# A change to a kernel

A Trainium2 kernel in Tile. Each change is traced through the code before it is run; then its result is given, and at the end why.

## The inputs

From the reference program:

~~~python
D_MODEL = 1024
BATCH = 1
SEQ = 2048
DEPTH = 1
GRID_W = 64
MIX_WIDTH = 2 * D_MODEL
HG_WIDTH = MIX_WIDTH // 2
HG_HEAD_DIM = 128
HG_HEADS = HG_WIDTH // HG_HEAD_DIM
HG_CHUNK = 32
NA_WIDTH = MIX_WIDTH - HG_WIDTH
NA_HEAD_DIM = 64
NA_HEADS = NA_WIDTH // NA_HEAD_DIM
NA_ROWS_MAX = 8
NA_KC = 16
NA_SPAN = 2 * NA_KC
IN_COLS = 5 * HG_WIDTH + 4 * NA_WIDTH
ADA_COLS = 3 * D_MODEL
DEEPNORM_ALPHA = (2 * DEPTH) ** 0.25
DEEPNORM_BETA = (8 * DEPTH) ** -0.25
LN_EPS = 1e-5
RMS_EPS = 1e-6
kernel_name = "hymba_hgrn2_natten_deepnorm_encoder"
_drawn_inputs = setup_inputs
def setup_inputs(seed: int = 0) -> dict:
    key = jax.random.key(seed)
    ks = jax.random.split(key, 12)
    f32 = jnp.float32
    x = jax.random.normal(ks[0], (BATCH, SEQ, D_MODEL), f32)
    c = jax.random.normal(ks[1], (BATCH, D_MODEL), f32)
    ada_w = jax.random.normal(ks[2], (DEPTH, D_MODEL, ADA_COLS), f32) * D_MODEL ** -0.5
    ada_b = jax.random.normal(ks[3], (DEPTH, ADA_COLS), f32) * 0.02
    w_in = jax.random.normal(ks[4], (DEPTH, D_MODEL, IN_COLS), f32) * D_MODEL ** -0.5
    lb_logits = jax.random.normal(ks[5], (2, DEPTH, HG_WIDTH), f32)
    hg_norm_g = 1.0 + 0.02 * jax.random.normal(ks[6], (DEPTH, HG_HEAD_DIM), f32)
    rpb = jax.random.normal(ks[7], (DEPTH, NA_HEADS, 2 * NA_ROWS_MAX - 1, 2 * NA_KC - 1), f32) * 0.1
    w_out = jax.random.normal(ks[8], (DEPTH, MIX_WIDTH, D_MODEL), f32) * (MIX_WIDTH ** -0.5 * DEEPNORM_BETA)
    ln_g = 1.0 + 0.02 * jax.random.normal(ks[9], (DEPTH, D_MODEL), f32)
    ln_b = 0.02 * jax.random.normal(ks[10], (DEPTH, D_MODEL), f32)
    return {"x": x, "c": c, "ada_w": ada_w, "ada_b": ada_b, "w_in": w_in, "lb_logits": lb_logits,
            "hg_norm_g": hg_norm_g, "rpb": rpb, "w_out": w_out, "ln_g": ln_g, "ln_b": ln_b}
def setup_inputs(seed=0):
    import zlib
    import numpy as np
    out = dict(_drawn_inputs(seed))
    spreads = {}
    factors = {'ada_b': 4.584, 'hg_norm_g': 68.912, 'rpb': 62.222, 'ln_g': 22.032, 'ln_b': 23.242}
    for name, (base, spread) in spreads.items():
        noise = np.random.default_rng([zlib.crc32(name.encode()), seed]).standard_normal(out[name].shape)
        drawn = base * np.exp(spread * noise) if base else spread * noise
        out[name] = __import__('jax').numpy.asarray(drawn.astype(out[name].dtype))
    for name, factor in factors.items():
        out[name] = (out[name] * factor).astype(out[name].dtype)
    return out
~~~

## The kernel

This version passes the check below. Parts that the changes do not touch are left out, as marked.

~~~python
import math
from contextlib import ExitStack, contextmanager
from itertools import chain
import concourse.bass as bass
import concourse.tile as tile
from concourse import mybir
from concourse.masks import make_identity
from concourse._compat import with_exitstack
F32 = mybir.dt.float32
F32R = mybir.dt.float32r
U32 = mybir.dt.uint32
AF = mybir.ActivationFunctionType
ALU = mybir.AluOpType
PSUM = bass.MemoryType.PSUM
D = 1024
SEQ = 2048
P = 128
KT = D // P
HALF = 1024
GRP = 512
NHEAD = 8
NPAIR = 8
GW = 64
BIG = -1.0e30
ECAP = 1.0e18
ALPHA = 2.0 ** 0.25
LN_EPS = 1e-5
PRI = 1500
RMS_EPS = 1e-6
KS = (0, 8, 24, 32)
WR = 4
AHEAD = 10
@with_exitstack
def body(ctx: ExitStack, tc: tile.TileContext, t):
    nc = tc.nc
    dve, act, pool, pe = nc.vector, nc.scalar, nc.gpsimd, nc.tensor
    dma = nc.sync.dma_start
    x, out = t["x"], t["out"]
    cp = ctx.enter_context(tc.tile_pool(name="cp", bufs=1))
    pp = ctx.enter_context(tc.tile_pool(name="pp", bufs=2, space=PSUM))
    main = ctx.enter_context(ExitStack())
    hp = main.enter_context(tc.tile_pool(name="hp", bufs=1))
    wp = main.enter_context(tc.tile_pool(name="wp", bufs=2))
    sh = main.enter_context(tc.tile_pool(name="sh", bufs=2))
    cur = {}
    @contextmanager
    def psum_phase(name, psb, pmap={}):
        with tc.tile_pool(name="p" + name, bufs=1, space=PSUM, reuse_waits="tile") as q:
            cur.update(psum=q, ps=psb, map=pmap)
            yield
    @contextmanager
    def phase(name, bufs, smap={}):
        with tc.tile_pool(name=name, bufs=1, reuse_waits="tile") as p:
            cur.update(pool=p, bufs=bufs, smap=smap)
            yield
    def dram(name, shape, dt=F32):
        if name in t:
            return t[name]
        return nc.dram_tensor(name, shape, dt, kind="Internal").ap()
# ... lines 60 to 75 left out
    def nm(s):
        cnt[0] += 1
        return f"{s}_{cnt[0]}"
    def tl(tag, dt=F32, shape=None):
        if tag in cur["smap"]:
            tag = cur["smap"][tag]
            return sh.tile([P, 512], dt, tag=tag, name=nm(tag), bufs=SH[tag])
        return cur["pool"].tile([P, 512] if shape is None else shape, dt, tag=tag, name=nm(tag), bufs=cur["bufs"].get(tag, 1))
    def short(dt=F32):
        return tl("s", dt)
    def ps(tag="mx"):
        if tag == "pj":
            return pp.tile([P, 512], F32, tag=tag, name=nm("pj"))
        tag = cur["map"].get(tag, tag)
        return cur["psum"].tile([P, 512], F32, tag=tag, name=nm("ps"), bufs=cur["ps"][tag])
    act.preload_act_table_set("natural_log_exp_and_others")
    ident = cp.tile([P, P], F32, name="ident")
    make_identity(nc, ident)
    ones = cp.tile([P, P], F32R, name="ones")
    pool.memset(ones.bitcast(F32), 1.0)
    eps_ln = cp.tile([P, 1], F32, name="eps_ln")
    pool.memset(eps_ln, LN_EPS)
    eps_rms = cp.tile([P, 1], F32, name="eps_rms")
    pool.memset(eps_rms, RMS_EPS)
    adab = cp.tile([P, 24], F32, name="adab")
    adab1 = cp.tile([P, KT], F32, name="adab1")
    shift = cp.tile([P, KT], F32, name="shift")
    scale1 = cp.tile([P, KT], F32, name="scale1")
    gatec = cp.tile([P, KT], F32, name="gatec")
    mod = {}
    def pinned(ins):
        return tc.keep_in_program_order(ins)
    def mod_silu():
        c8, r = (cp.tile([P, KT], F32, name=n) for n in ("c8", "c8r"))
# ... lines 110 to 118 left out
        for i in range(2):
            pc = ps("pt")
            pe.matmul(pc, ones.bitcast(F32), diag[:, i * 512:(i + 1) * 512], start=True, stop=True)
            act.activation(mod["c"][:, i * 512:(i + 1) * 512], pc, AF.Copy)
    def mod_load(k):
        mod["w", k] = tl("ada", shape=[P, 2 * D])
        dma(mod["w", k], t["ada_m"][k])
    def mod_sum(k):
        for s, (dst, bias) in enumerate(((shift, adab), (scale1, adab1))):
            w, c = mod["w", k][:, s * D:(s + 1) * D], slice(k, k + 1)
            dve.tensor_tensor_reduce(w, w, mod["c"], scale=1.0, scalar=bias[:, c], op0=ALU.mult, op1=ALU.add, accum_out=dst[:, c])
    gsum = cp.tile([P, KT], F32, name="gsum")
    def gate_load(m):
        if m == 0:
            mod["h"] = [short(), short()]
            for i in range(2):
                dma(mod["h"][i], c_d[i * 512:(i + 1) * 512].rearrange("(o n) -> o n", o=1).to_broadcast([P, 512]))
        mod[m] = [tl("x"), tl("x")]
        for i in range(2):
            dma(mod[m][i], t["ada_g"][m][:, i * 512:(i + 1) * 512])
    def gate_sum(m):
        at = adab[:, 16 + m:17 + m]
        for i, dst in enumerate((gsum[:, m:m + 1], gatec[:, m:m + 1])):
            w = mod[m][i]
            pinned(dve.tensor_tensor_reduce(w, w, mod["h"][i], scale=1.0, scalar=at, op0=ALU.mult, op1=ALU.add, accum_out=dst))
            at = dst
        if m == KT - 1:
            dma(gate_d.rearrange("m p -> p m"), gatec)
    def rstd_of(dst, var):
        n = dst.shape[1]
        v = cp.tile([P, n], F32, tag=f"rs_v{n}", name=nm("v"), bufs=2)
        dve.tensor_scalar(v, var, 1.0, LN_EPS, op0=ALU.mult, op1=ALU.add)
        l = cp.tile([P, n], F32, tag=f"rs_l{n}", name=nm("l"), bufs=2)
        act.activation(l, v, AF.Ln)
        act.activation(dst, l, AF.Exp, scale=-0.5)
        dve.tensor_mul(l, dst, dst)
        dve.tensor_mul(l, l, v)
        dve.tensor_scalar(l, l, -0.5, 1.5, op0=ALU.mult, op1=ALU.add)
        dve.tensor_mul(dst, dst, l)
    def x_load(g, rows=range(4)):
        xs = []
        for i in rows:
            xt = [tl("x"), tl("x")]
            r0 = g * GRP + i * P
            for a in range(2):
                dma(xt[a], x[r0:r0 + P, a * 512:(a + 1) * 512])
            xs.append(xt)
        return xs
    def x_stat(mv, xs, i, pin=lambda x: x):
        st = cp.tile([P, 2, 6], F32, tag="bnst", name=nm("bnst"), bufs=4)
        for a in range(2):
            pin(dve.bn_stats(st[:, a, :], xs[i][a]))
        dve.bn_aggr(mv[:, i, :], st)
    def x_rates(mv):
        r = cp.tile([P, 4], F32, tag="xr", name=nm("xr"), bufs=2)
        rstd_of(r, mv[:, :, 1])
        b = cp.tile([P, 4], F32, tag="xb", name=nm("xb"), bufs=2)
        dve.scalar_tensor_tensor(b, mv[:, :, 0], -1.0, r, op0=ALU.mult, op1=ALU.mult)
        return mv, r, b
    def x_mv():
        return cp.tile([P, 4, 2], F32, tag="xmv", name=nm("xmv"), bufs=2)
    def x_stats(xs, pin=lambda x: x):
        mv = x_mv()
        for i in range(4):
            x_stat(mv, xs, i, pin)
        return x_rates(mv)
    def x_scale(xs, how, a, on_act=2, rows=range(4)):
        mv, r, b = how
        for i in rows:
            if i < on_act:
                act.activation(xs[i][a], xs[i][a], AF.Identity, scale=r[:, i:i + 1], bias=b[:, i:i + 1])
            else:
                dve.tensor_scalar(xs[i][a], xs[i][a], mv[:, i, 0:1], r[:, i:i + 1], op0=ALU.subtract, op1=ALU.mult)
    def h_turn(xs, k):
        pt = ps("pt")
        for i in range(4):
            pe.transpose(pt[:, i * P:(i + 1) * P], xs[i][k // 4][:, (k % 4) * P:(k % 4 + 1) * P], ident)
        return pt
    def h_high(pt, k, hi, early=False):
        tmp = short()
        act.activation(tmp, pt, AF.Identity, scale=scale1[:, k:k + 1], bias=shift[:, k:k + 1])
        if early:
            act.activation(hi, tmp, AF.Copy)
        else:
            dve.tensor_copy(hi, tmp)
        return tmp
    def h_piece(xs, k, hi, lo):
        tmp = h_high(h_turn(xs, k), k, hi)
        dve.tensor_tensor(lo, tmp, hi, op=ALU.subtract)
    hts = {}
    def h_alloc():
        for g in range(2):
            for k in range(KT):
                for s in range(2):
                    hts[g, k, s] = hp.tile([P, GRP], F32R, tag=f"h{g}_{k}_{s}", name=nm("h"))
    def load_split(src, nb, alloc=None, pri=PRI, raws=None):
        his, los = [], []
        with tc.high_priority(offset=pri):
            for i in range(nb):
                raw = raws() if raws else wp.tile([P, 512], F32, tag="wraw", name=nm("wr"), bufs=WR)
# ... lines 219 to 221 left out
                else:
                    hi = wp.tile([P, 512], F32R, tag="whi", name=nm("wh"), bufs=4)
                    lo = wp.tile([P, 512], F32R, tag="wlo", name=nm("wl"), bufs=4)
# ... lines 225 to 229 left out
    def proj_mm(pz, his, los, g, k):
        wh = his[k // 4][:, (k % 4) * P:(k % 4 + 1) * P]
        wl = los[k // 4][:, (k % 4) * P:(k % 4 + 1) * P]
        for n, (a, b) in enumerate(((wh, hts[g, k, 0]), (wh, hts[g, k, 1]), (wl, hts[g, k, 0]))):
            pe.matmul(pz, a, b, start=(k == 0 and n == 0), stop=(k == KT - 1 and n == 2))
    def vproj(src, dst, half, feed=None, fine=False):
        his, los = feed.take(4) if feed else load_split(lambda i: src[:, i * 512:(i + 1) * 512], 4)
        for t2 in range(2):
            pzs = [ps("pj"), ps("pj")]
            for k in range(KT):
                wh, wl = (w[k // 2][:, (k % 2) * 256:(k % 2 + 1) * 256] for w in (his, los))
                for tp in range(2):
                    for i in range(2):
                        g, o = divmod(((t2 * 2 + tp) * 2 + i) * P, GRP)
                        hh, hl = (hts[g, k, s][:, o:o + P] for s in range(2))
                        for n, (a, b) in enumerate(((hh, wh), (hh, wl), (hl, wh))):
                            pe.matmul(pzs[tp][:, i * 256:(i + 1) * 256], a, b, start=(k == 0 and n == 0 and i == 0), stop=(k == KT - 1 and n == 2), skip_group_check=True)
                if k % 2:
                    if k == KT - 1:
# ... lines 249 to 258 left out
    lbt = cp.tile([P, 16], F32, name="lbt")
    l1m = cp.tile([P, 16], F32, name="l1m")
    lg = cp.tile([P, 16], F32, name="lbl")
    def lower_bounds():
        pinned(dve.tensor_tensor(lbt, lg, lg, op=ALU.subtract))
        act.activation(lbt, lbt, AF.Exp)
        dve.reciprocal(lg, lbt)
        dve.tensor_mul(lbt, lbt, lg)
        dve.tensor_tensor(lbt, lbt, lbt, op=ALU.subtract)
        dve.tensor_scalar(l1m, lbt, -1.0, 1.0, op0=ALU.mult, op1=ALU.add)
        act.activation(l1m, l1m, AF.Ln)
    normg = cp.tile([P, 1], F32, name="normg")
    sfb, pdb, pd_i, msk = [], [], [0], {}
    def hgrn_init():
        p = cur["pool"]
        msk["mskd"] = p.tile([P, 3, 32], F32, tag="mskd", name="mskd")
        dma(msk["mskd"], t["mskd"])
        for i in range(2):
            b = p.tile([P, 2 * P], F32, tag=f"pdb{i}", name=f"pdb{i}")
            pool.memset(b, 0.0)
            pdb.append(b)
        for u in range(NHEAD):
            sfb.append(p.tile([P, P], F32, tag=f"sfb{u}", name=f"sfb{u}"))
    def sigmoid(e):
        dve.tensor_scalar_min(e, e, ECAP)
        act.activation(e, e, AF.Ln, bias=1.0)
        act.activation(e, e, AF.Exp, scale=-1.0)
    def rms_out(u, g, o_sb, sg, tok):
        sq = tl("t")
        act.activation(sq, o_sb, AF.Square)
        sh_ = tl("rh", F32R)
        dve.tensor_copy(sh_, sq)
        sl_ = tl("rl", F32R)
        dve.tensor_tensor(sl_, sq, sh_, op=ALU.subtract)
        yield
        pss = ps("ss")
        pe.matmul(pss, ones, sh_, start=True, stop=False)
        pe.matmul(pss, ones, sl_, start=False, stop=True)
        r = tl("t")
        act.activation(r, pss, AF.Ln, scale=1.0 / 128.0, bias=eps_rms)
        act.activation(r, r, AF.Exp, scale=-0.5)
        dve.tensor_mul(r, r, o_sb)
        yv = tl("t")
        dve.tensor_tensor(yv, r, sg, op=ALU.mult)
        dma(yT[u][:, tok:tok + 512], yv)
    def v4(tl, b):
        return tl.rearrange("p (n c) -> p n c", c=b)
    HCOL = (("f", 2048), ("b", 3072), ("q", 0), ("i", 1024), ("g", 4096))
    KUS = 0.68
    def hgrn_dense(u, half, bygroup=False, reload=None, feed=None):
        st = {"e": {}, "q": {}, "v": {}, "sg": {}}
        def out(n, g, pz):
            if n in "fb":
                with tc.high_priority(offset=PRI):
                    e = tl("e")
                    act.activation(e, pz, AF.Exp, scale=-1.0)
                st["e"][int(n == "b"), g] = e
            elif n == "q":
                with tc.high_priority(offset=PRI):
                    q = tl("q")
                    act.activation(q, pz, AF.Copy)
                st["q"][g] = q
            elif n == "i":
                with tc.high_priority(offset=PRI):
                    v = tl("vo")
                    act.activation(v, pz, AF.Copy)
                st["v"][g] = v
            else:
                with tc.high_priority(offset=PRI):
                    gt = tl("gt")
                    act.activation(gt, pz, AF.Copy, scale=normg[:, 0:1])
                    r = tl("gt")
                    act.activation(r, pz, AF.Exp, scale=-1.0)
                sigmoid(r)
                sg = tl("sg")
                dve.tensor_tensor(sg, gt, r, op=ALU.mult)
                st["sg"][g] = sg
        for gs in ((0,), (1,)) if bygroup else ((0, 1),):
            for n, c0 in HCOL:
                wv = t["w_in"][(c0 + u * P) // P]
                his, los = feed.take(2) if feed else load_split(lambda i: wv[:, i * 512:(i + 1) * 512], 2)
                for g in gs:
                    pz = ps("pj")
                    for k in range(KT):
                        proj_mm(pz, his, los, g, k)
                        if k == KT - 1:
                            out(n, g, pz)
                        if feed:
                            if g == gs[-1] and k % 4 == 3:
                                feed.free()
                            feed.tick()
                        yield KUS
            if reload:
                reload(gs[0])
        return st
    HTOT = 2 * len(HCOL) * KT * KUS
    def hgrn(u, half, st, tail):
        zs, qs, sgs, vts = st["e"], st["q"], st["sg"], st["v"]
        S = {}
        if half == 1:
            S[0, 0] = sfb[u]
        ubs, decs, qibs, os_ = {}, {}, {}, {}
        decb_all = tl("decb", shape=[P, 8])
        def rates(d, g):
            col = d * 8 + u
            e = zs[d, g]
            dve.tensor_scalar_min(e, e, ECAP)
            L = tl("g")
            act.activation(L, e, AF.Ln, bias=1.0)
            c = tl("c")
            act.activation(c, e, AF.Ln, scale=lbt[:, col:col + 1], bias=1.0)
            r = tl("g")
            act.activation(r, L, AF.Exp, scale=-1.0, bias=l1m[:, col:col + 1])
            dve.tensor_tensor(e, e, r, op=ALU.mult)
            for b in range(4):
                lo, hi = b * P, (b + 1) * P
                if d == 0:
                    sl = slice(lo, hi)
                else:
                    sl = slice(hi - 1, lo - 1 if lo else None, -1)
                dve.tensor_tensor_scan(c[:, sl], c[:, sl], L[:, sl], 0.0, op0=ALU.add, op1=ALU.subtract)
            return c, e
        def ends(d, g, c, k):
            last = 127 if d == 0 else 0
            ei = tl("ei")
            act.activation(ei, c, AF.Exp)
            dec = tl("dec", shape=[P, 4])
            dve.tensor_copy(dec, v4(ei, P)[:, :, last])
            decs[d, g] = dec
            if d == 1:
                dve.tensor_copy(decb_all[:, g * 4:g * 4 + 4], v4(ei, P)[:, :, last])
            qi = tl(f"qi{d}")
            dve.tensor_mul(qi, qs[g], ei)
            qibs[d, g] = qi
            de = tl("de")
            for b in range(4):
                sl = slice(b * P, (b + 1) * P)
                act.activation(de[:, sl], c[:, sl], AF.Exp, scale=-1.0, bias=c[:, b * P + last:b * P + last + 1])
            dve.tensor_mul(de, k, de)
            return de
        def turned(src, tag):
            pk = ps("tr")
            for b in range(4):
                pe.transpose(pk[:, b * P:(b + 1) * P], src[:, b * P:(b + 1) * P], ident)
            ke = tl(tag)
            act.activation(ke, pk, AF.Copy)
            return ke
        def updates(ke, v):
            pu = ps("pu")
            for b in range(4):
                pe.matmul(pu[:, b * P:(b + 1) * P], ke[:, b * P:(b + 1) * P], v[:, b * P:(b + 1) * P], start=True, stop=True)
            return pu
        def forward_states(g, pu):
            for b in range(4):
                bb = g * 4 + b
                if half == 0 and bb == 7:
                    sn = sfb[u]
                else:
                    sn = tl("Sf", shape=[P, P])
                if (0, bb) in S:
                    dve.scalar_tensor_tensor(sn, S[0, bb], decs[0, g][:, b:b + 1], pu[:, b * P:(b + 1) * P], op0=ALU.mult, op1=ALU.add)
                else:
                    dve.tensor_copy(sn, pu[:, b * P:(b + 1) * P])
                S[0, bb + 1] = sn
        def diagonal_factors(g, cs, ks):
            kx, qx = tl("kx", shape=[P, 1024]), tl("qx", shape=[P, 1024])
            kslot, q4 = [], kx.rearrange("p (n h c) -> p n h c", h=4, c=16)
            for d in range(2):
                kslot.append(q4[:, :, ::3, :] if d == 0 else q4[:, :, 2:0:-1, :])
                c = cs[d].rearrange("p (n h c) -> p n h c", h=2, c=16)
                mid = c[:, :, d:d + 1, 0:1] if d else c[:, :, 0:1, 15:16]
                dve.tensor_tensor(kslot[d], c, mid.to_broadcast([P, 16, 2, 16]), op=ALU.subtract)
            q3 = qx.rearrange("p (n h c) -> p n h c", h=2, c=32)
            act.activation(q3, kx.rearrange("p (n h c) -> p n h c", h=2, c=32)[:, :, ::-1, :], AF.Exp)
            act.activation(kx, kx, AF.Exp, scale=-1.0)
            dve.tensor_tensor(q3, q3, qs[g].rearrange("p (n o c) -> p n o c", o=1, c=32).to_broadcast([P, 16, 2, 32]), op=ALU.mult)
            for d in range(2):
                dve.tensor_tensor(kslot[d], kslot[d], ks[d].rearrange("p (n h c) -> p n h c", h=2, c=16), op=ALU.mult)
            return kx, qx
        def diagonal(kx, qx):
            pb = ps("pb")
            for b in range(4):
                for k0, n, dst in ((0, 64, b * 64), (32, 32, 256 + b * 32)):
                    for j in range(4):
                        o = (b * 4 + j) * 64
                        pe.matmul(pb[j * 32:(j + 1) * 32, dst:dst + n], kx[:, o + k0:o + k0 + 32], qx[:, o:o + n],
                                  start=True, stop=True, skip_group_check=True, tile_position=(0, j * 32))
            return pb
        def level_factors(w, g, cs, ks):
            n2 = 512 // (2 * w)
            xq, xk = tl("x"), tl("x")
            cv = {d: cs[d].rearrange("p (n s c) -> p n s c", s=2, c=w) for d in range(2)}
            kv = {d: ks[d].rearrange("p (n s c) -> p n s c", s=2, c=w) for d in range(2)}
            xqv = xq.rearrange("p (n s c) -> p n s c", s=2, c=w)
            xkv = xk.rearrange("p (n s c) -> p n s c", s=2, c=w)
            rf = cv[0][:, :, 0, w - 1:w].to_broadcast([P, n2, w])
            rb = cv[1][:, :, 1, 0:1].to_broadcast([P, n2, w])
            dve.tensor_tensor(xkv[:, :, 0, :], rf, cv[0][:, :, 0, :], op=ALU.subtract)
            dve.tensor_tensor(xqv[:, :, 1, :], cv[0][:, :, 1, :], rf, op=ALU.subtract)
            dve.tensor_tensor(xkv[:, :, 1, :], rb, cv[1][:, :, 1, :], op=ALU.subtract)
            dve.tensor_tensor(xqv[:, :, 0, :], cv[1][:, :, 0, :], rb, op=ALU.subtract)
            act.activation(xk, xk, AF.Exp)
            act.activation(xq, xq, AF.Exp)
            dve.tensor_mul(xkv[:, :, 0, :], xkv[:, :, 0, :], kv[0][:, :, 0, :])
            dve.tensor_mul(xkv[:, :, 1, :], xkv[:, :, 1, :], kv[1][:, :, 1, :])
            dve.tensor_mul(xq, xq, qs[g])
            return xk, xq
        def level(w, pa, xk, xq):
            for b in range(4):
                for s0 in range(0, P, 32):
                    t0 = s0 // 64 * 64 if w == 32 else 64 - s0 // 64 * 64
                    pe.matmul(pa[s0:s0 + 32, b * P + t0:b * P + t0 + 64], xk[:, b * P + s0:b * P + s0 + 32],
                              xq[:, b * P + t0:b * P + t0 + 64], start=True, stop=True, skip_group_check=True, tile_position=(0, s0))
        def masked(pa, pb):
            pm = tl("pm")
            act.activation(pm, pa, AF.Copy)
            pd = pdb[pd_i[0] % 2]
            pd_i[0] += 1
            for m, (o, src) in enumerate(((0, v4(pb[:, 0:256], 64)[:, :, 0:32]), (0, v4(pb[:, 256:384], 32)), (P, v4(pb[:, 0:256], 64)[:, :, 32:64]))):
                dve.copy_predicated(v4(pd[:, o:o + P], 32), msk["mskd"][:, m:m + 1, :].to_broadcast([P, 4, 32]).bitcast(U32), src)
            for j in range(4):
                sl = slice(j * 32, (j + 1) * 32)
                dve.tensor_tensor(v4(pm, P)[sl, :, sl], v4(pd[sl, 0:P], 32), v4(pd[sl, P:2 * P], 32), op=ALU.add)
            return pm
        def outputs(g, v, pm):
            po = ps("po")
            for b in range(4):
                sl = slice(b * P, (b + 1) * P)
                bb = g * 4 + b
                has_f = (0, bb) in S
                has_b = not (g == 1 and b == 3)
                pe.matmul(po[:, sl], v[:, sl], pm[:, sl], start=(b == 0), stop=not (has_f or has_b), skip_group_check=True)
                if has_f:
                    pe.matmul(po[:, sl], S[0, bb], qibs[0, g][:, sl], start=False, stop=not has_b, skip_group_check=True)
            os_[g] = po
        for g in range(2):
            v = turned(vts[g], "v")
            next(tail, None)
            cs, ks = {}, {}
            cs[0], ks[0] = rates(0, g)
            yield 5
            next(tail, None)
            cs[1], ks[1] = rates(1, g)
            de0 = ends(0, g, cs[0], ks[0])
            yield 5
            next(tail, None)
            ke0 = turned(de0, "ke")
            de1 = ends(1, g, cs[1], ks[1])
            kx, qx = diagonal_factors(g, cs, ks)
            yield 3
            next(tail, None)
            forward_states(g, updates(ke0, v))
            ke1 = turned(de1, "ke")
            yield 3
            next(tail, None)
            pu = updates(ke1, v)
            if g == 0:
                ub = tl("ub")
                act.activation(ub, pu, AF.Copy)
                ubs[g] = ub
            else:
                ubs[g] = pu
            pb = diagonal(kx, qx)
            lf = [(w, *level_factors(w, g, cs, ks)) for w in (32, 64)]
            yield 6
            next(tail, None)
            pa = ps("pa")
            for w, xk, xq in lf:
                level(w, pa, xk, xq)
            pm = masked(pa, pb)
            yield 5
            outputs(g, v, pm)
        for _ in tail:
            pass
        return hgrn_tail(u, half, sgs, ubs, decs, qibs, os_, decb_all)
    HSUM = 54
    def hgrn_tail(u, half, sgs, ubs, decs, qibs, os_, decb_all):
        R = None
        if half == 0:
            ds_ = tl("dsuf", shape=[P, 8])
            pool.memset(ds_[:, 7:8], 1.0)
            for b in range(6, -1, -1):
                dve.tensor_mul(ds_[:, b:b + 1], ds_[:, b + 1:b + 2], decb_all[:, b + 1:b + 2])
        obs = {}
        for g in (1, 0):
            po = os_[g]
            pend = []
            for b in range(3, -1, -1):
                sl = slice(b * P, (b + 1) * P)
                if R is not None:
                    pend.append((sl, R))
                if half == 0 and g == 0 and b == 0:
                    break
                rn = tl("Sb", shape=[P, P])
                if R is None:
                    dve.tensor_copy(rn, ubs[g][:, sl])
                else:
                    dve.scalar_tensor_tensor(rn, R, decs[1, g][:, b:b + 1], ubs[g][:, sl], op0=ALU.mult, op1=ALU.add)
                R = rn
            yield
            for sl, r in pend:
                pe.matmul(po[:, sl], r, qibs[1, g][:, sl], start=False, stop=True, skip_group_check=True)
            ob = tl("t")
            act.activation(ob, po, AF.Copy)
            tk = slice(g * 512, (g + 1) * 512)
            if half == 0:
                dma(op_d[u][:, tk], ob)
                dma(sg_d[u][:, tk], sgs[g])
                qb = tl("t")
                for b in range(4):
                    sl = slice(b * P, (b + 1) * P)
                    dve.tensor_scalar(qb[:, sl], qibs[1, g][:, sl], ds_[:, g * 4 + b:g * 4 + b + 1], 1.0, op0=ALU.mult, op1=ALU.mult)
                dma(qb_d[u][:, tk], qb)
            else:
                yield from rms_out(u, g, ob, sgs[g], HALF + g * 512)
        if half == 1:
            for g in range(2):
                tk = slice(g * 512, (g + 1) * 512)
                qb, o1, sg = tl("cl"), tl("cl"), tl("cl")
                dma(qb, qb_d[u][:, tk])
                dma(o1, op_d[u][:, tk])
                dma(sg, sg_d[u][:, tk])
                yield
                po = ps("pc")
                pe.matmul(po, R, qb, start=True, stop=True)
                dve.tensor_tensor(o1, po, o1, op=ALU.add)
                yield from rms_out(u, g, o1, sg, g * 512)
    def bias_fill():
        bigt = tl("big", shape=[P, 448])
        pool.memset(bigt, BIG)
        rows = tint.rearrange("a j q r h k -> (a j q) (r h k)").rearrange("(x y) m -> y x m", y=P)
        src = bigt.rearrange("p (o m) -> p o m", o=1).to_broadcast([P, 3, 448])
        pinned(dma(rows[:, :, 0:448], src))
        pinned(dma(rows[:, :, 960:1408], src))
    def bias_rows():
        rp = cp.tile([120, 62], F32, name="rp")
        for hh in range(2):
            src = t["rpb"][0, hh * 15, 0:1]
            pinned(dma(rp[:, hh * 31:hh * 31 + 31], bass.AP(src.tensor, src.offset, [[930, 8], [31, 15], [1, 31]])))
        return rp
    def bias_tables(rp):
        nbt = tl("nb", shape=[P, 3072])
        pool.memset(nbt, BIG)
        def put(j, i0, i1, kc0, dk, s0, ds):
            n = i1 - i0
            o = j * 1024 + i0 * 64 + kc0
            dst = bass.AP(nbt.tensor, nbt[:, o:o + 1].offset, [[nbt.ap[0][0], 120], [64 + dk, n], [32, 2], [1, 16]])
            src = bass.AP(rp.tensor, rp[:, s0:s0 + 1].offset, [list(rp.ap[0]), [ds, n], [31, 2], [1, 16]])
            pinned(dve.tensor_scalar(dst, src, 8.0, None, op0=ALU.mult))
        put(0, 0, 9, 0, 0, 15, -1)
        put(0, 9, 16, 1, 1, 7, 0)
        put(1, 0, 16, 0, 1, 7, 0)
        put(2, 0, 8, 8, 1, 7, 0)
        put(2, 8, 16, 16, 0, 7, -1)
        pinned(dma(nb_d, nbt[0:120]))
    def bias_pair(p):
        src = nb_d[p * 15:(p + 1) * 15].rearrange("r (q m) -> r q m", m=64)
        pinned(dma(tint[p].rearrange("j q r h k -> r (j q) (h k)")[7:15], src[3:11]))
        pinned(dma(tedge[p].rearrange("j q r h k -> r (j q) (h k)"), src))
    JT = (0, 1, 1, 2)
    def table_ap(tab, nrow, jt, nq, row0, n):
        base = tab[jt, 0, row0, 0, 0:1]
        return bass.AP(tab.tensor, base.offset, [[64, nq], [nrow * 64, 16], [1, n * 64]])
    def load_bias(p, j, kind):
        bt = tl("bias", shape=[P, cur["bias"], 2, 32])
        bf = bt.rearrange("p a h k -> p (a h k)")
        jt = JT[j]
        if kind == "mid":
            dma(bf, table_ap(tint[p], 22, jt, 8, 0, 15))
        elif kind == "top":
            dma(bf[0:64, 0:11 * 64], table_ap(tint[p], 22, jt, 4, 4, 11))
            dma(bf[64:128, 0:8 * 64], table_ap(tedge[p], 15, jt, 4, 4, 8))
            pool.memset(bf[64:128, 8 * 64:11 * 64], BIG)
        else:
            pool.memset(bf[0:64, 0:4 * 64], BIG)
            dma(bf[0:64, 4 * 64:12 * 64], table_ap(tedge[p], 15, jt, 4, 0, 8))
            dma(bf[64:128, 0:12 * 64], table_ap(tint[p], 22, jt, 4, 4, 12))
        return bt
    pbuf, pb_i = [], [0]
    def natten_init(n, half):
        pbuf.clear()
        cur["bias"] = (11, 15)[half]
        for i in range(n):
            b = tl("pbuf")
            pool.memset(b[:, 352:512], 0.0)
            pbuf.append(b)
        keysets.clear()
        for i in range(2 - half):
            keysets.append({z: tl(f"{z}{i}", F32R, [P, (12, 28)[half] * GW]) for z in ("KA", "KB", "KL")})
    NCOL = (("q", 5120), ("k", 6144), ("g", 8192))
    NCOL0 = (("k", 6144), ("q", 5120), ("g", 8192))
    def evac(pt):
        raw = tl("raw")
        with tc.high_priority(offset=PRI):
            act.activation(raw, pt, AF.Copy)
        return raw
    class Feed:
        def __init__(self, cts):
            self.cts, self.raws, self.tiles = cts, [], []
        def load(self, n):
            while len(self.raws) < min(n, len(self.cts)):
                wv = t["w_in"][self.cts[len(self.raws)]]
                with tc.high_priority(offset=PRI):
                    self.raws.append([])
                    for i in range(2):
                        raw = wp.tile([P, 512], F32, tag="wraw", name=nm("wr"), bufs=WR)
                        dma(raw, wv[:, i * 512:(i + 1) * 512])
                        self.raws[-1].append(raw)
        def split(self, n):
            self.load(n)
            while len(self.tiles) < min(n, len(self.cts)):
                self.tiles.append(([], []))
                for raw in self.raws[len(self.tiles) - 1]:
                    hi = wp.tile([P, 512], F32R, tag="whi", name=nm("wh"), bufs=4)
                    lo = wp.tile([P, 512], F32R, tag="wlo", name=nm("wl"), bufs=4)
                    tc.keep_in_program_order(act.activation(hi, raw, AF.Copy))
                    dve.tensor_tensor(lo, raw, hi, op=ALU.subtract)
                    for x, y in zip(self.tiles[-1], (hi, lo)):
                        x.append(y)
    class Chunks:
        def __init__(self, srcs):
            self.srcs, self.raws, self.tiles, self.taken, self.due = srcs, [], [], 0, []
        def load(self, n):
            while len(self.raws) < min(n, len(self.srcs)):
                with tc.high_priority(offset=PRI):
                    raw = wp.tile([P, 512], F32, tag="wraw", name=nm("wr"), bufs=WR)
                    dma(raw, self.srcs[len(self.raws)])
                    self.raws.append(raw)
        def split(self, ahead=WR):
            n = len(self.tiles)
            if n == len(self.srcs):
                return
            raw = self.raws[n]
            hi = wp.tile([P, 512], F32R, tag="whi", name=nm("wh"), bufs=4)
            lo = wp.tile([P, 512], F32R, tag="wlo", name=nm("wl"), bufs=4)
            pinned(act.activation(hi, raw, AF.Copy))
            dve.tensor_tensor(lo, raw, hi, op=ALU.subtract)
            self.tiles.append((hi, lo))
            self.load(n + 1 + ahead)
        def free(self, lag=2):
            self.due.append(lag)
        def tick(self):
            self.due = [n - 1 for n in self.due]
            while self.due and self.due[0] <= 0:
                self.due.pop(0)
                self.split()
        def take(self, n):
            self.taken += n
            return Part(self, self.taken - n, 0), Part(self, self.taken - n, 1)
    class Part:
        def __init__(self, feed, at, s):
            self.feed, self.at, self.s = feed, at, s
        def __getitem__(self, i):
            return self.feed.tiles[self.at + i][self.s]
    def first_srcs():
        r = [t["w_v"][0][:, i * 512:(i + 1) * 512] for i in range(4)]
        for u in range(1, 8):
            if u % 2 == 0:
                r += [t["w_v"][u // 2][:, i * 512:(i + 1) * 512] for i in range(4)]
            r += [t["w_in"][c // P + u][:, i * 512:(i + 1) * 512] for _, c in NCOL0 for i in range(2)]
        return r + [t["w_in"][c // P][:, i * 512:(i + 1) * 512] for _, c in HCOL for i in range(2)]
    def first_stream(st, feed):
        if st.p % 2 == 0:
            for _ in vproj(t["w_v"][st.p // 2], nv_d[st.p // 2], 0, feed):
                feed.tick()
                yield 2.9
        todo = []
# ... lines 726 to 765 left out
    NLEN = 2 * len(NCOL) * KT * KUS
    VLEN = 8 * 2.9
    def vstream(*pairs):
        for p2 in pairs:
            for _ in vproj(t["w_v"][p2], nv_d[p2], 1):
                yield 2.9
    TILE = ((0, 11), (4, 15), (12, 15), (20, 12))
    KIND = ("top", "mid", "mid", "bot")
    KBASE = (0, 4)
    KPIECE = (((0, 8, 0, 0), (8, 12, 1, 0)), ((0, 8, "k0", 0), (8, 12, "k1", 0), (12, 16, 0, 0), (16, 20, 0, 256), (20, 28, 1, 0)))
    keysets = []
    class Prep:
        def __init__(self, p, half, raws):
            self.p, self.half, self.raws = p, half, raws
            self.Q, self.V, self.sg, self.bias, self.bk = {}, {}, {}, {}, {}
        def fetch(self, name):
            store, n0, n1 = {"q": (nq_d, 0, 512), "g": (ng_d, 0, 512), "k0": (nk_d, 0, 512), "k1": (nk_d, 512, 768)}[name]
            raw = tl("bk")
            dma(raw[:, 0:n1 - n0], store[self.p][:, n0:n1])
            self.bk[name] = raw
        def src(self, n, R):
            if self.half == 0:
                return self.raws[n][0]
            return self.bk[n] if R == 1 else self.raws[n][R - 2]
        def q(self, R):
            raw = self.src("q", R)
            rv = raw.rearrange("p (r j c) -> p j r c", j=4, c=16)[:, :, ::-1, :]
            a, b = tl("Q", F32R), tl("Q", F32R)
            av, bv = (z.rearrange("p (j r c) -> p j r c", j=4, c=16) for z in (a, b))
            keep = pinned if raw is self.bk.get("q") else lambda x: x
            keep(act.activation(av[0:64], rv[0:64], AF.Copy))
            keep(act.activation(bv[64:128], rv[64:128], AF.Copy))
            dve.tensor_tensor(av[64:128], rv[0:64], av[0:64], op=ALU.subtract)
            dve.tensor_tensor(bv[0:64], rv[64:128], bv[64:128], op=ALU.subtract)
            self.Q[R] = (a, b)
# ... lines 801 to 813 left out
        def v(self, c, tag=None):
            vt = tl(tag or ("V2" if c > 4 else "V"))
            tok = (KBASE[self.half] + c * 4) * GW
            for j in range(4):
                src = nv_d[self.p // 2][tok + KS[j], self.p % 2 * P:self.p % 2 * P + 1]
                dma(vt[:, j * P:(j + 1) * P], bass.AP(src.tensor, src.offset, [[GW * 256, 4], [256, 32], [1, P]]))
            self.V[c] = vt
        def gate(self, R):
            raw = self.src("g", R)
            sg = tl("sg")
            keep = pinned if raw is self.bk.get("g") else lambda x: x
            keep(act.activation(sg, raw, AF.Exp, scale=-1.0))
            sigmoid(sg)
            dve.tensor_tensor(sg, raw, sg, op=ALU.mult)
            self.sg[R] = sg
        def piece(self, n, g):
            if n == "k":
                self.k(g)
                dma(nk_d[self.p][:, 256:768] if g else nk_d[self.p][:, 0:256], self.raws[n][g] if g else self.raws[n][g][:, 256:512])
            elif g:
                dma({"q": nq_d, "g": ng_d}[n][self.p], self.raws[n][g])
            elif n == "q":
                self.q(0)
            else:
                self.gate(0)
        def table(self, kind, j):
            key = kind, JT[j]
            if key not in self.bias:
                self.bias[key] = load_bias(self.p, j, kind)
            return self.bias[key]
    class Natten:
        def __init__(self, st):
            self.st, self.p, self.half = st, st.p, st.half
            self.r_base = KBASE[self.half]
            self.po, self.left = {}, {}
            self.order = [(R, j) for R in ((1, 2, 3) if self.half else (0,)) for j in range(4)]
        def scores(self, R, j):
# ... lines 851 to 856 left out
            def kv(z):
                return keys[z].rearrange("p (r c) -> p r c", c=GW)[:, k0 - self.r_base:k0 - self.r_base + nr, KS[j]:KS[j] + 32]
            for hh in range(2):
                pe.matmul(scs[hh][:, 0:nk], qs[hh], kv(("KA", "KB")[hh]), start=True, stop=False, skip_group_check=True)
            for hh in range(2):
                hs_ = slice(hh * 64, hh * 64 + 64)
                pe.matmul(scs[hh][:, 0:nk], qs[hh][hs_], kv("KL")[hs_], start=False, stop=True, skip_group_check=True)
            out, mxs = [], []
            def shifted(hh):
                s, sc = pbuf[pb_i[0] % len(pbuf)], scs[hh]
                pb_i[0] += 1
                mx = cp.tile([P, 3], F32, tag="mx", name=nm("mx"), bufs=6)
                out.append(s)
                mxs.append(mx)
                return dve.tensor_tensor_reduce(s[:, 0:nk].rearrange("p (r c) -> p r c", c=32), sc[:, 0:nk].rearrange("p (r c) -> p r c", c=32),
                                                bt[:, 0:nr, hh, :], scale=-0.125, scalar=3.0e38, op0=ALU.add, op1=ALU.min, accum_out=mx[:, 0:1])
            def powers(hh):
                s, mx = out[hh], mxs[hh]
                act.activation(s[:, 0:nk], s[:, 0:nk], AF.Exp, scale=-1.0, bias=mx[:, 0:1], accum_out=mx[:, 1:2])
            def shares(hh):
                s, mx = out[hh], mxs[hh]
                dve.reciprocal(mx[:, 2:3], mx[:, 1:2])
                dve.tensor_scalar(s[:, 0:nk], s[:, 0:nk], mx[:, 2:3], 1.0, op0=ALU.mult, op1=ALU.mult)
# ... lines 880 to 892 left out
        def turned(self, R, ss):
            nch = (TILE[R][1] * 32 + P - 1) // P
            pts = []
            for hh, s in enumerate(ss):
                ptp = ps("pt")
                for c in range(nch):
                    pe.transpose(ptp[:, c * P:(c + 1) * P], s[:, c * P:(c + 1) * P], ident)
                pt = tl("pt")
                with tc.high_priority(offset=PRI):
# ... lines 902 to 907 left out
        def sums(self, R, j, pts):
# ... lines 909 to 913 left out
            for c in range(nch):
                for hh in range(2):
                    hs_ = slice(hh * 64, hh * 64 + 64)
                    pe.matmul(self.po[R][hs_, j * P:(j + 1) * P], self.st.V[c0 + c][:, j * P + hh * 64:j * P + hh * 64 + 64], pts[hh][:, c * P:(c + 1) * P],
                              start=(c == 0), stop=(c == nch - 1), skip_group_check=True, tile_position=(0, hh * 64))
            self.left[R] -= 1
            if self.left[R] == 0:
# ... lines 921 to 928 left out
    def prep_now(st):
        return {0: [(st.k, 3), (st.k, 4)], 1: [(st.q, 3), (st.gate, 2)], 2: [(st.v, 5), (st.v, 6)], 4: [(st.gate, 3), (st.table, "bot", 0)],
                6: [(st.table, "bot", 1)], 7: [(st.table, "bot", 3)]}
    def prep_next(st):
        return {0: [(st.fetch, "q")], 1: [(st.fetch, "k0")], 2: [(st.fetch, "k1")], 3: [(st.fetch, "g")], 4: [(st.q, 1)], 5: [(st.k, 0)],
                6: [(st.v, 0), (st.v, 1), (st.v, 2)], 7: [(st.q, 2)], 8: [(st.k, 1), (st.k, 2), (st.table, "mid", 0)],
                10: [(st.v, 3), (st.v, 4), (st.table, "mid", 1)], 11: [(st.table, "mid", 3), (st.gate, 1)]}
    def first_next(st):
        return {0: [(st.v, 0)], 1: [(st.table, "top", 0), (st.v, 1)], 2: [(st.v, 2)], 3: [(st.table, "top", 1)]}
# ... lines 938 to 963 left out
    def turn(pipe, n):
        if len(pipe) >= n:
            m, r, c, ss = pipe[-n]
            pipe[-n][3] = m.turned(r, ss)
    SH = {"e": 8, "q": 4, "vt": 4, "gt": 2, "sg": 4, "bk": 4}
    HPS = ({"tr": 1, "pu": 1, "pa": 1, "pb": 1, "po": 2}, {"ss": "po", "pc": "po"})
    NPS = {"sc": 2, "pt": 2, "po": 2}
    HB = {"c": 3, "qi0": 1, "qi1": 2, "v": 2, "pm": 1, "ub": 1, "Sf": 5, "Sb": 5, "pd": 1, "dec": 4, "decb": 1, "dsuf": 1, "g": 3, "ei": 1, "de": 2, "ke": 1, "kx": 1, "qx": 1, "x": 4, "t": 2, "cl": 3, "rh": 1, "rl": 1}
    SB_ = {"ada": 4, "x": 16, "nb": 1}
    NB0 = {"V": 6, "pbuf": 4, "pt": 4, "yv": 1, "bias": 3, "x": 8, "s": 3}
    NB1 = {"V": 6, "pbuf": 5, "pt": 4, "yv": 1, "bias": 3, "Q": 6}
    SMS = {"raw": "e", "s": "sg", "w0": "bk", "w1": "q", "w2": "vt", "w2l": "gt", "vo": "vt"}
    SM0 = {"raw": "e", "Q": "q", "sg": "sg", "e": "e", "q": "q", "vo": "vt", "gt": "gt"}
    SMH = {"V0": "gt", "e": "e", "q": "q", "vo": "vt", "gt": "gt", "sg": "sg", "raw": "e", "bk": "bk"}
    SM1 = {"raw": "e", "sg": "sg", "vo": "vt", "bk": "bk", "V2": "q", "wr": "vt", "wr2": "gt"}
    def startup():
# ... lines 980 to 983 left out
        def w_load(a):
            for i in range(3):
                dma(wraw[i][a], t["w_in"][NCOL0[i][1] // P][:, a * 512:(a + 1) * 512])
        def w_split(i, a):
            hi, lo = tl(f"w{i}", F32R), tl("w2l" if i == 2 else f"w{i}", F32R)
            act.activation(hi, wraw[i][a], AF.Copy)
            dve.tensor_tensor(lo, wraw[i][a], hi, op=ALU.subtract)
            ws[i][0].append(hi)
            ws[i][1].append(lo)
# ... lines 993 to 1003 left out
        def turn_(g, k):
            pts[g, k] = h_turn(xs[g], k)
        def high(g, k):
            tmps[g, k] = h_high(pts[g, k], k, hts[g, k, 0], True)
        def low(g, k):
            dve.tensor_tensor(hts[g, k, 1], tmps[g, k], hts[g, k, 0], op=ALU.subtract)
        def stat(g, i):
            x_stat(mvs[g], xs[g], i)
        def rates(g):
            how[g] = x_rates(mvs[g])
        def scale(g, a, n, rows=range(4)):
            x_scale(xs[g], how[g], a, n, rows)
# ... lines 1016 to 1038 left out
        acc = {(0, 0): ps("sc"), (1, 0): ps("sc"), (2, 0): ps("po")}
        values = vproj(t["w_v"][0], nv_d[0], 0, feed, True)
        rows = {n: [None, None] for n, _ in NCOL0}
        order = [(g, k) for g in range(2) for k in range(KT)]
# ... lines 1043 to 1084 left out
        def rows(g):
            xs[g] = x_load(2 + g)
        how = {}
        def stats(g):
            how[g] = x_stats(xs[g], pinned)
        def scale(g, a):
            x_scale(xs[g], how[g], a)
        def piece(g, k):
            a, b = short(F32R), short(F32R)
            h_piece(xs[g], k, a, b)
            dma(hs[k][:, 0, g * GRP:(g + 1) * GRP], a.bitcast(F32))
            dma(hs[k][:, 1, g * GRP:(g + 1) * GRP], b.bitcast(F32))
# ... lines 1097 to 1121 left out
    def border_dense(dense):
        yield from vstream(0)
        yield from dense
        yield from vstream(1)
    BTOT = NLEN + 2 * VLEN
    def drain(gen):
        while True:
            try:
                next(gen)
            except StopIteration as e:
                return e.value
    def weave(mix, dense, total, steps, last=0, ahead=0.0):
        got, done, cum = [], [0.0], 0.0
        def upto(x):
            while done[0] < x and not got:
                try:
                    done[0] += next(dense)
                except StopIteration as e:
                    got.append(e.value)
        share = HTOT / total if last else 1.0
        upto(ahead)
        while True:
            try:
                cum += next(mix)
# ... lines 1146 to 1161 left out
    def reload(g):
        for k in range(KT):
            for s in range(2):
                hts[g, k, s] = hp.tile([P, GRP], F32R, tag=f"h{g}_{k}_{s}", name=nm("h"))
                dma(hts[g, k, s].bitcast(F32), hs[k][:, s, g * GRP:(g + 1) * GRP])
# ... lines 1167 to 1183 left out
    def load_wo(k, n, hi, lo, eng):
        raw = tl("wr")
        dma(raw, t["w_out"][k * P:(k + 1) * P, n * 512:(n + 1) * 512])
        act.activation(hi, raw, AF.Copy)
        eng.tensor_tensor(lo, raw, hi, op=ALU.subtract)
        wo[k, n] = (hi, lo)
    wraws = {}
    def wo_load(n, *ks):
        for k in ks:
            wraws[k, n] = tl("wr2" if k in (4, 5) else "wr")
            dma(wraws[k, n], t["w_out"][k * P:(k + 1) * P, n * 512:(n + 1) * 512])
    def wo_split(n, *ks):
        for k in ks:
            hi, lo = (hp.tile([P, GRP], F32R, tag=f"h{n}_{k}_{s}", name=nm("wo")) for s in range(2))
            tc.keep_in_program_order(act.activation(hi, wraws[k, n], AF.Copy))
            dve.tensor_tensor(lo, wraws[k, n], hi, op=ALU.subtract)
            wo[k, n] = (hi, lo)
    def y_raw(tt, q):
        raw = wp.tile([P, 512], F32, tag="wraw", name=nm("yr"), bufs=WR)
        dma(raw.rearrange("p (a b) -> p a b", b=P), yq[q][:, :, tt * P:(tt + 1) * P])
        return raw
    def y_load(tt, q, alloc=None):
        raw = y_raw(tt, q)
        if alloc:
            hi, lo = alloc(), alloc()
        else:
            hi = wp.tile([P, 512], F32R, tag="whi", name=nm("yh"), bufs=4)
            lo = wp.tile([P, 512], F32R, tag="wlo", name=nm("yl"), bufs=4)
        act.activation(hi, raw, AF.Copy)
        pool.tensor_tensor(lo, raw, hi, op=ALU.subtract)
        return hi, lo
    yraws, yhl = {}, {}
    def y_early(*tts):
        for tt in tts:
            for q in range(2):
                yraws[tt, q] = y_raw(tt, q)
    def y_split(*tts):
        for tt in tts:
            for q in range(2):
                hi = wp.tile([P, 512], F32R, tag="whi", name=nm("yh"), bufs=4)
                lo = wp.tile([P, 512], F32R, tag="wlo", name=nm("yl"), bufs=4)
                tc.keep_in_program_order(act.activation(hi, yraws[tt, q], AF.Copy))
                dve.tensor_tensor(lo, yraws[tt, q], hi, op=ALU.subtract)
                yhl[tt, q] = hi, lo
    def y_mm(pz, n, q, yhl, i, first, last):
        kk = slice(i * P, (i + 1) * P)
        yh, yl = yhl
        wh, wl = wo[q * 4 + i, n]
        pe.matmul(pz, yh[:, kk], wh, start=first, stop=False)
        pe.matmul(pz, yh[:, kk], wl, start=False, stop=False)
        pe.matmul(pz, yl[:, kk], wh, start=False, stop=last)
    def out_part(tt, pz, q0, q1, s0, s1):
        for q in range(q0, q1):
            yhl = y_load(tt, q)
            for i in range(4):
                for n in range(2):
                    y_mm(pz[n], n, q, yhl, i, q == s0 and i == 0, q == s1 - 1 and i == 3)
    def out_stream(tts):
        for a in range(0, len(tts), 2):
# ... lines 1243 to 1257 left out
    def out_last(tt, pz):
        yhl = [y_load(tt, q, lambda: tl("yl", F32R)) for q in range(4)]
        for n in range(2):
            for q in range(4):
                for i in range(4):
                    y_mm(pz[n], n, q, yhl[q], i, q == 0 and i == 0, q == 3 and i == 3)
    def out_fin(tt, pz, lng, lnb, gt):
        tk = slice(tt * P, (tt + 1) * P)
        xt = [tl("xt"), tl("xt")]
        st = cp.tile([P, 2, 6], F32, tag="bnst", name=nm("bnst"), bufs=4)
# ... lines 1268 to 1278 left out
        mv = cp.tile([P, 2], F32, tag="bnmv", name=nm("bnmv"), bufs=4)
        dve.bn_aggr(mv, st)
        r = cp.tile([P, 1], F32, tag="bnr", name=nm("bnr"), bufs=4)
# ... lines 1282 to 1287 left out
    NE = 4
    LU = 6
    LP = 0
# ... lines 1291 to 1324 left out
    OB = {"xt": 6}
    SMO = {"raw": "e", "yl": "e", "lnc": "sg", "lnd": "gt", "tmp": "vt", "wr": "q"}
# ... lines 1327 to 1377 left out
def kernel(**inputs):
# ... lines 1379 to 1382 left out
    for name, a in _arrays(inputs).items():
        arrays[f"in_{name}"] = a
        t[name] = nc.dram_tensor(f"in_{name}", a.shape, mybir.dt.from_np(a.dtype), kind="ExternalInput").ap()
    t["out"] = nc.dram_tensor("out_0", (SEQ, D), F32, kind="ExternalOutput").ap()
    with tile.TileContext(nc, schedule_with_timeline_sim=True) as tc:
        body(tc, t)
    r = _run(nc, [arrays], core_ids=[0])
    return r.results[0]["out_0"].reshape(1, SEQ, D)
~~~

## The check

Each version is built for the chip and then run in the instruction-level simulator with its race detector on. The run must end, and the outputs must be finite and agree with the reference within bounds. A version can fail by a data race, a semaphore race, a deadlock, NaN or inf, wrong values, a read of memory that it has not written, or a refusal by the build. The simulator fills memory that was never written with NaN and refuses most reads of bytes that still belong to an earlier tile. Tile gives a tile its slot at its first write; tiles of one tag take their slots in the order in which the code first writes them, while other ready work may be reordered; a deadlock over slots is found when the kernel is built. The race detector takes semaphore waits and drains, with what follows from them, as order. Queue order serves between TensorE's matmuls and transposes, except in the row-tile case below; on another engine it does not order a compute instruction's write after an earlier compute instruction's read, whatever the distance. It also counts as data races, when nothing orders them, two engines on one PSUM bank and 32-partition quadrant, reads included; two matmuls from different row tiles of one tiling mode into one bank and quadrant; and two Pool instructions in which different Q7 cores both read or both write the same 16 partitions, the cores being counted from each operand's start partition. A wait on an engine's compute instruction covers its earlier compute instructions. Most reads of SBUF or PSUM bytes last written under another tensor's name are refused, padding included.

## Change 1, to the kernel above

~~~diff
--- before.py
+++ after.py
@@ -466,9 +466,9 @@
         def level(w, pa, xk, xq):
             for b in range(4):
                 for s0 in range(0, P, 32):
-                    t0 = s0 // 64 * 64 if w == 32 else 64 - s0 // 64 * 64
-                    pe.matmul(pa[s0:s0 + 32, b * P + t0:b * P + t0 + 64], xk[:, b * P + s0:b * P + s0 + 32],
-                              xq[:, b * P + t0:b * P + t0 + 64], start=True, stop=True, skip_group_check=True, tile_position=(0, s0))
+                    t0 = b * P + (s0 ^ w) // w * w
+                    pe.matmul(pa[s0:s0 + 32, t0:t0 + w], xk[:, b * P + s0:b * P + s0 + 32], xq[:, t0:t0 + w],
+                              start=True, stop=True, skip_group_check=True, tile_position=(0, s0))
         def masked(pa, pb):
             pm = tl("pm")
             act.activation(pm, pa, AF.Copy)
@@ -518,10 +518,10 @@
                 ubs[g] = ub
             else:
                 ubs[g] = pu
-            pb = diagonal(kx, qx)
             lf = [(w, *level_factors(w, g, cs, ks)) for w in (32, 64)]
             yield 6
             next(tail, None)
+            pb = diagonal(kx, qx)
             pa = ps("pa")
             for w, xk, xq in lf:
                 level(w, pa, xk, xq)
~~~

### Trace

1. The diff, hunk by hunk.
- Hunk 1, `level`: the column start `t0` and the width change. For `w == 32` each matmul writes 32 columns of `pa` (tag "pa", one PSUM bank) instead of 64, and reads 32 columns of `xq`. For `w == 64` the width stays 64.
- Hunk 2, `hgrn`: `pb = diagonal(kx, qx)` moves from before `level_factors` to after `yield 6` and `next(tail, None)`. It touches PSUM tag "pb" and the lifetimes of tags "kx" and "qx".

2. `w == 64`, new against old. `(s0 ^ 64) // 64 * 64` gives 64, 64, 0, 0 for `s0` = 0, 32, 64, 96. The old `64 - s0 // 64 * 64` gives 64, 64, 0, 0. With `b * P` folded into `t0`, these 16 matmuls are identical to the old ones.

3. `w == 32`, new. `(s0 ^ 32) // 32 * 32` gives 32, 0, 96, 64. For `b = 0` the writes are:
- partitions 0:32, columns 32:64
- partitions 32:64, columns 0:32
- partitions 64:96, columns 96:128
- partitions 96:128, columns 64:96

For `b = 2` add 256; for `b = 3`, `s0 = 64` writes columns 480:512, inside the 512-column tile. The old code wrote columns 0:64 for `s0` = 0, 32 and 64:128 for `s0` = 64, 96, which included the diagonal 32×32 blocks.

4. Are the new operands legal? The output has 32 partitions starting at `s0`, matching `tile_position=(0, s0)`. The moving operand `xq[:, t0:t0 + w]` has the output's width. `level_factors` writes both halves `xqv[:, :, 0, :]` and `xqv[:, :, 1, :]`, so every column read is written. All matmuls use row tile 0, so queue order on TensorE covers them. Each has `start=True, stop=True`, and no sum depends on bits cleared by a neighbour.

5. Coverage of `pa` per block `b`, both levels together. Quadrant 0 gets columns 32:64 (w=32) and 64:128 (w=64); 0:32 is missing. Quadrant 1 gets 0:32 and 64:128; 32:64 is missing. Quadrant 2 gets 96:128 and 0:64; 64:96 is missing. Quadrant 3 gets 64:96 and 0:64; 96:128 is missing. Four diagonal blocks for each of four `b`: 16 blocks of 32×32 that no instruction writes under this tile's name. The Trainium skill, "PSUM — Partial Sum Buffer", states that a first matmul clears the status bits over its zero region and leaves the data of bytes it does not address untouched, so `start=True` does not fill the gaps.

6. Who reads `pa`? `masked` begins with `act.activation(pm, pa, AF.Copy)`, the whole [128, 512] tile. Does a line narrow this read? None does; the diff leaves it as it was. Each `ps("pa")` is a new tile named by `nm("ps")`, with `"pa": 1` in `HPS`. On the first trip (first head, `g = 0`) the bank's diagonal blocks hold what an earlier PSUM phase left under another tensor's name, or were never written. On later trips they would belong to an earlier tile likewise. The lines that open the PSUM phases are left out, so the earlier owner is not named here.

7. Does the later overwrite rescue it? `dve.tensor_tensor(v4(pm, P)[sl, :, sl], ...)` replaces exactly those diagonal blocks of `pm` with sums from `pd`, so the stale values would never reach `outputs`. That explains why the old diagonal products were surplus arithmetically. The overwrite comes after the ScalarE copy, though, and the check refuses the read itself when the bytes were last written under another name. The copy meets that refusal on the first `masked` call.

8. Hunk 2: slots. "kx" and "qx" have one buffer each and are now released one step later; their next write is in `diagonal_factors` for the next `g`, after `diagonal` in code order. "pb" has its own bank and is still read in `masked` of the same trip. The tail step that now precedes `diagonal` allocates at most from "po" (through "pc"), "t", "rh" and "rl", none of which wait on `pb`, `kx` or `qx`. `level_factors` takes four "x" tiles of four, freed by `level`, which needs nothing later in code order. No cycle is formed.

9. Hunk 2: neighbours. On TensorE `diagonal` now sits directly before `level`; they write different banks from row tile 0. The dependency of `copy_predicated` on `pb` is tracked by tile access and survives the move.

10. Weighing. The build should accept the kernel, and the move in hunk 2 adds no hazard. The read in step 6 covers unwritten diagonal blocks on every schedule. If the bank were wholly fresh and the read only returned NaN, step 7 would hide it in the output; that leaves a small chance of a pass or of a NaN report. After earlier PSUM phases the bank is more likely to hold another tile's bytes. The forecast is a refused read of `pa` at the first `act.activation(pm, pa, AF.Copy)`.

Verdict before the run: it reads memory that it has not written, or goes out of bounds (chance of passing: 5 in 100).

### Result

The version read memory that it had not written, or went out of bounds.

~~~text
RuntimeError: Attempt to read data for psum tensor ps_1019_5630 (id: 256) accessed memory that's potentially conflicting with
  - ps_146_641 (line 90, id: 20)
  - ps_929_5101 (line 90, id: 235)
~~~

## Trying a fix

Step 6 found this fault. The refused tile ps_1019_5630 is most likely the first `pa`. The message names ps_146_641 and ps_929_5101, both allocated at line 90, as earlier tiles on its bytes. The repair keeps the ScalarE copy off the 16 diagonal blocks, which preserves the narrower matmuls.

~~~diff
--- before.py
+++ after.py
@@ -472,5 +472,8 @@
         def masked(pa, pb):
             pm = tl("pm")
-            act.activation(pm, pa, AF.Copy)
+            for j in range(4):
+                for lo, hi in ((0, j * 32), ((j + 1) * 32, P)):
+                    if lo < hi:
+                        act.activation(v4(pm, P)[j * 32:(j + 1) * 32, :, lo:hi], v4(pa, P)[j * 32:(j + 1) * 32, :, lo:hi], AF.Copy)
             pd = pdb[pd_i[0] % 2]
             pd_i[0] += 1
~~~

Six copies now read exactly the columns that `level` writes in each quadrant, and the four `dve.tensor_tensor` writes fill the diagonal blocks of `pm`, so `outputs` finds all of it written. The new risk is that ScalarE and VectorE write disjoint parts of one `pm` slot; both must wait for its former readers, as Tile already arranges for mixed writers in `load_bias`. The moved `diagonal` could still hide a second fault. A pass is likely. Chance of passing: 88 in 100.

The patched version passed the check.

The run confirms the repair in the simulator; the patched version was not run on a chip. It cures the fault: the copies no longer touch the diagonal blocks, and both hunks of the change stay. It gives up the single ScalarE copy, since each `masked` call now issues six. That the refused tile was the first `pa` stays a likely reading. The moved `diagonal` passed together with the rest.

## Why change 1 failed

The deciding rule is the check's: most reads of SBUF or PSUM bytes last written under another tensor's name are refused, and the ScalarE copy in `masked` is such a read. Before the change the 64-wide `w == 32` matmuls also wrote the diagonal blocks, and so protected the whole-tile copy in `masked`. The message does not print a tag, but narrowing only the read of `pa` removed the refusal, so the tensor is `pa`.

Only the checker objects, as the later overwrite of those blocks in `pm` shows (chip not run).

The trace in hindsight. The deciding steps 5, 6 and 7 hold. Step 6's claim about earlier owners rested on the left-out lines that open the PSUM phases, and step 10's "more likely to hold another tile's bytes" was a guess. The message settles that doubt: the bank was not fresh. The build accepted the kernel. The patched version keeps the moved `pb = diagonal(kx, qx)` and passes, which agrees with steps 8 and 9 for the simulator.

To carry over. When a change narrows matmul outputs into a PSUM tile, add up the partitions and columns that all writers have written before each later read of that tile, and compare them with that read. Blocks that are overwritten downstream in the copy still count as read.
